# A change to a kernel

A Trainium2 kernel in raw Bass. Each change is traced through the code before it is run; then its result is given, and at the end why.

## The inputs

From the reference program:

~~~python
D_MODEL = 2048
BATCH = 1
SEQ = 256
DEPTH = 2
W_CONV = D_MODEL // 2
HEAD_DIM = 64
N_Q_HEADS = (D_MODEL // 2) // HEAD_DIM
N_KV_HEADS = N_Q_HEADS // 4
GQA_GROUP = N_Q_HEADS // N_KV_HEADS
W_ATT = N_Q_HEADS * HEAD_DIM
W_KV = N_KV_HEADS * HEAD_DIM
W_MIX = W_CONV + W_ATT
IN_SPLITS = [W_CONV, W_CONV, W_CONV, W_ATT, W_KV, W_KV, W_ATT]
W_IN = sum(IN_SPLITS)
CONV_WIDTH = 31
CONV_PAD = CONV_WIDTH // 2
WINDOW = 128
BLK = 128
NUM_BUCKETS = 32
MAX_DISTANCE = 128
PLE_DIM = 256
EPS = 1e-6
NEG = -1e30
N_MIXERS = 2
BLOCK = 128
NEG_INF = -1e30
RMS_EPS = 1e-6
FOX_HEAD_DIM = 64
FOX_HEADS = D_MODEL // FOX_HEAD_DIM
FOX_WIDTH = FOX_HEADS * FOX_HEAD_DIM
FOX_IN = 4 * FOX_WIDTH + FOX_HEADS
SWA_HEAD_DIM = 64
SWA_Q_HEADS = D_MODEL // SWA_HEAD_DIM
SWA_KV_HEADS = SWA_Q_HEADS // 8
SWA_GROUP = SWA_Q_HEADS // SWA_KV_HEADS
SWA_WINDOW = 128
SWA_WIDTH = SWA_Q_HEADS * SWA_HEAD_DIM
SWA_KV_WIDTH = SWA_KV_HEADS * SWA_HEAD_DIM
ROPE_THETA = 500000.0
def setup_inputs(seed=0):
    out = dict(first_inputs(seed))
    for name, value in second_inputs(seed + 1).items():
        if name != "x":
            out[name + "_2"] = value
    return out
def setup_inputs(seed=0):
    import zlib
    import numpy as np
    out = dict(_drawn_inputs(seed))
    spreads = {}
    factors = {'norm_g': 5.873,
     'conv_b': 4.519,
     'cln_g': 7.49,
     'cln_b': 8.0,
     'sink': 8.0,
     'pe_g': 4.456,
     'norm_g_2': 6.484,
     'swa_sinks_2': 35.066,
     'final_g_2': 7.501}
    for name, (base, spread) in spreads.items():
        noise = np.random.default_rng([zlib.crc32(name.encode()), seed]).standard_normal(out[name].shape)
        drawn = base * np.exp(spread * noise) if base else spread * noise
        out[name] = __import__('jax').numpy.asarray(drawn.astype(out[name].dtype))
    for name, factor in factors.items():
        out[name] = (out[name] * factor).astype(out[name].dtype)
    return out
~~~

## The kernel

This version passes the check below. Parts that the changes do not touch are left out, as marked.

~~~python
from contextlib import ExitStack, contextmanager
import numpy as np
import concourse.bass as bass
from concourse import mybir
F32 = mybir.dt.float32
F32R = mybir.dt.float32r
ALU = mybir.AluOpType
ACT = mybir.ActivationFunctionType
AX = mybir.AxisListType
P = 128
S = 256
D = 2048
KT = D // P
NB = S // P
CH = 512
CT = CH // P
RING = 4
PK = 2
PIECES = KT // PK
AHEAD = 3
HD = 64
GH = CH // HD
# ... lines 23 to 27 left out
TAPS = 31
PAD = TAPS // 2
SP_ = S + 2 * PAD
NDVE = CC
# ... lines 32 to 37 stand in the diff
C_VAL, C_GLU, C_Z, C_Q, C_KV, C_GATE = 0, 2, 4, 6, 8, 9
PER = {
    "fox": dict(
        act_step=8, att_done=8, bias_in=48, dve_step=16, gate_act=1, gemm_done=32, gemm_free=4,
        masked=1, maxed=1, mb_free=1, normed=8, o_ready=2, ob_free=1, operand_ready=1, ot_done=2,
        ot_used=1, pool_step=1, pt_done=8, s_free=8, scored=8, t_free=8, w_rounded=32, w_split=32,
        w_used=32, weights_ready=8, y_rounded=1),
    "swa": dict(
        act_step=9, att_done=8, dve_step=20, gate_act=1, gemm_done=16, gemm_free=2, keys_in=48,
# ... lines 47 to 52 left out
class Tally:
# ... lines 54 to 58 left out
    def inc(self, name, by=1):
        self.n[name] = self.n.get(name, 0) + by
        self.latest = name
        return self.sems[name], by
    def dma(self, name):
        self.n[name] = self.n.get(name, 0) + 16
        return self.sems[name], 16
    def again(self, name, back=0):
        v = self.n.get(name, 0) - back
        if v < 1:
            raise ValueError(f"a wait for {v} {name}")
        for reg, per in self.loops:
            if per.get(name):
                v = reg * per[name] + v
        return self.sems[name], v
    def see(self, name, by=1):
        self.skip(name, by)
        return self.again(name)
    def own(self):
        return self.again(self.latest)
    def skip(self, name, by=1):
        self.n[name] = self.n.get(name, 0) + by
    @contextmanager
    def loop(self, eng, name, turns):
        before = dict(self.n)
# ... lines 84 to 99 left out
def two_blocks(nc, x, p, norm_g, w_in, conv_w, conv_b, cln_g, cln_b, sink, rel_bias, w_out, w_pe, pe_g,
               w_pg, final_g, norm_g_2, fox_w_in_2, fox_b_f_2, fox_w_out_2, swa_w_in_2, swa_sinks_2,
               swa_w_out_2, final_g_2, ident_c, tri_c, onehot_c, band_c, masks_c, rope_c, rot_c, out):
    depth = w_in.shape[0]
    per_layer = 11 + 4 + 4 + 4
    with ExitStack() as ctx:
        def sb(name, shape, dt=F32):
            return ctx.enter_context(nc.sbuf_tensor(name, [P] + shape, dt))
        def bank(name, n=1):
# ... lines 109 to 122 left out
        gate = sb("gate", [CT, S])
# ... lines 124 to 131 left out
        ones = sb("ones", [P])
# ... lines 133 to 162 left out
        vec_rows = cacc[:, 0, 0:P]
        cvec_rows = cacc[0:3 * depth * CC, 1, 0:P]
        conv_rows = cacc[0:depth * TAPS, 2:6, :].rearrange("p a b -> p (a b)")
        G = [bank("g0", 2)[:, :], bank("g1", 2)[:, :]]
        AA = bank("att", 4)
        SB, TB, OB, MB = (AA[:, i * CH:(i + 1) * CH] for i in range(4))
        ACC = {0: G[0], 1: G[1], "S": AA[:, 0:2 * CH], "O": AA[:, 2 * CH:4 * CH]}
        def x_bank(g, n):
            return ((G[1][:, (n // 2) * CH:(n // 2 + 1) * CH], (SB, TB)[n // 2])[g % 2])[:, (n % 2) * S:(n % 2 + 1) * S]
        rel_d = nc.dram_tensor("rel_scratch", [16, REL], F32, kind="Internal").ap()
        ck_d = nc.dram_tensor("ck_scratch", [FH, S], F32, kind="Internal").ap()
# ... lines 174 to 180 stand in the diff
            keys_ready keys_swapped q_swapped turned_zero keys_out keys_in sig_ready
            f_done f_used lf_step lf_turned lf_by_token lf_ln cum_done cum_used ck_ready ck_out roped rope_used q_ready
            out_scaled out_done rows_turned rows_copied row_new row_sq row_half row_done gain_in q_roped ones_set vec_turned vec_done lf_done
            x_rounded y_rounded p_rounded masked ln_centred conv_gated keys_roped waited""".split()
# ... lines 185 to 201 left out
        HP = PIECES // 2
# ... lines 203 to 207 left out
        def _(sp):
            t = Tally(sems, PER)
            piece = [0]
            def load(src):
# ... lines 212 to 217 left out
                dst = stage[:, slot, 0:int(np.prod(src.shape[1:]))]
                dst = dst.rearrange("p (k n) -> p k n", k=src.shape[1])
                if len(src.shape) == 4:
                    for i in range(2):
                        sp.dma_start(dst[:, :, i * S:(i + 1) * S], src[:, :, i, :]).then_inc(*t.dma(f"w_loaded{slot}"))
                else:
                    sp.dma_start(dst, src).then_inc(*t.dma(f"w_loaded{slot}"))
            def chunk(w, col, order=INORDER, before=None):
                for n, i in enumerate(order):
                    if before and n in before:
                        before[n]()
                    load(w(PK * i, PK * i + PK, col))
# ... lines 230 to 240 stand in the diff
            def consts():
                L = lambda ap: ap.rearrange("l (k p) -> (l k) p", p=P)
                one = lambda ap: ap.rearrange("(k p) -> k p", p=P)
                at = depth * KT
                for src in (L(pe_g), one(final_g), L(norm_g_2), one(final_g_2)):
                    fetch(vec_rows[at:at + src.shape[0], :], src)
                    at += src.shape[0]
                for i, src in enumerate((conv_b, cln_g, cln_b)):
                    n = depth * CC
# ... lines 250 to 258 left out
            for l in range(depth):
                def bias(g):
                    sp_src = bass.AP(tensor=rel_d.tensor, offset=rel_d.offset + g * GH * REL,
                                     ap=[[1, P], [REL, GH], [1, CM]])
                    sp.dma_start(cm[:, :, :], sp_src).then_inc(*t.dma("bias_in"))
                def bias0():
                    sp.wait_ge(*t.again("rel_out"))
# ... lines 266 to 271 left out
                    sp.sem_inc(sems["waited"], 1)
                    bias(1)
                wi = lambda a, b, c: win[:, l, a:b, c * CH:(c + 1) * CH]
                vg = win[:, l, :, 0:2 * WC].rearrange("p k (h n c) -> p k h n c", h=2, c=S)
# ... lines 276 to 282 stand in the diff
                        before = {4: bias1}
                    if n < 4:
                        chunk(lambda a, b, n: vg[:, a:b, :, n, :], n, before=before)
                    else:
                        chunk(wi, c, before=before)
                t.skip("maxed")
                for c in range(4):
                    load(wpe[:, l, :, c * CH:(c + 1) * CH])
# ... lines 291 to 298 left out
            def fox_bias(g):
# ... lines 300 to 303 left out
                src = ck_d.rearrange("(g c) s -> g c s", c=GH)[g]
                for i, b in enumerate((0, 0, 1)):
                    sp.dma_start(cm[:, :, i * P:(i + 1) * P], row_to_partitions(src[:, b * P:(b + 1) * P], P)).then_inc(*t.dma("bias_in"))
# ... lines 307 to 329 left out
            def swa_keys(g):
# ... lines 331 to 334 left out
                for i in range(2):
                    sp.dma_start(kk[i * HD:(i + 1) * HD, 0, 0:S], k_d[g]).then_inc(*t.dma("keys_in"))
                sp.dma_start(v[:, :, 0:HD], v_d.rearrange("(b p) (g e) -> p g b e", p=P, e=HD)[:, g]).then_inc(*t.dma("keys_in"))
# ... lines 338 to 346 left out
            def gain_rows():
                sp.wait_ge(*t.again("w_used", 9))
                sp.sem_inc(sems["waited"], 1)
                sp.dma_start(row_gain, row_to_partitions(final_g_2, P)).then_inc(*t.dma("gain_in"))
# ... lines 351 to 355 left out
            for b in range(NB):
                for at, end in ((0, CH), (CH, 3 * CH)):
                    sp.wait_ge(*t.see("out_scaled"))
                    sp.sem_inc(sems["waited"], 1)
                    sp.dma_start(out[0, b * P:(b + 1) * P, at:end], ROW[b][:, at:end]).then_inc(*t.dma("out_done"))
# ... lines 361 to 376 left out
        def _(pe):
            t = Tally(sems, PER)
            piece = [0]
            def gemm_piece(kind, acc, xh, xl, i, order, first, last, slots, halves=False):
# ... lines 381 to 383 left out
                for n in range(PK):
# ... lines 385 to 397 left out
                    if kind in ("N", "KV"):
                        width = CH if kind == "N" else S
                        for b in range(NB):
                            for m, (w, xx) in enumerate(terms):
                                at = b * CH if kind == "N" else CH + b * S
# ... lines 403 to 422 left out
            def chunk(kind, x_, parity, work=None, ready=False, order=INORDER, pieces=PIECES, begin=True, end=True, back=1, halves=False):
                xh, xl = x_
                if begin:
# ... lines 426 to 429 left out
                    if parity == "O":
                        pe.wait_ge(*t.again("ob_free"))
                        pe.wait_ge(*t.again(misc_reader[0]))
# ... lines 433 to 439 stand in the diff
            XY = ((a_hi, a_lo), (b_hi, b_lo))
            misc_reader = ["vec_done"]
            def taken():
                pe.wait_ge(*t.again("gemm_free", 1))
            def stats(sums=1):
# ... lines 445 to 493 left out
            def turn(kind, i):
                def go():
                    pe.wait_ge(*t.again("t_free"))
                    pe.wait_ge(*t.see("normed", 2))
                    for j in (2 * i, 2 * i + 1):
                        for n, (kb, qb) in enumerate(tiles(kind)):
                            c, _ = score_cols(kind, qb)
# ... lines 501 to 505 left out
            def attend(kind, values):
                def go():
# ... lines 508 to 512 left out
                    for i in range(GH // 2):
                        dst, at = (OB, MB)[i // 2], (i % 2) * S
                        for kb in range(NB):
                            n = [x[0] for x in pairs].index(kb)
                            first = pairs[n][1]
                            for j in (2 * i, 2 * i + 1):
                                mm = pe.matmul(dst[half(j):half(j) + HD, at + first * P:at + S], values(j, kb),
# ... lines 520 to 523 left out
                    t.skip("mb_free")
                    misc_reader[0] = "mb_free"
                return go
            def heads(kind, values, at=0, extra=()):
# ... lines 528 to 546 stand in the diff
                pe.transpose(MB[:, 0:n], vec_rows[0:n, :], ident[0:n, :][:, 0:n]).then_inc(*t.inc("gains_turned"))
                t.skip("gains_done")
            def turn_consts():
                pe.wait_ge(*t.see("consts_in", 16 * CONSTS))
                pe.wait_ge(*t.again("gains_done"))
                pe.wait_ge(*t.again("h_new"))
                pe.transpose(MB[:, 0:P], vec_rows, ident[:, :])
                n = cvec_rows.shape[0]
                pe.transpose(MB[:, P:P + n], cvec_rows, ident[0:n, :][:, 0:n])
                n = depth * TAPS
                for c in range(CC):
                    mm = pe.transpose(OB[:, c * n:(c + 1) * n], conv_rows[:, c * P:(c + 1) * P], ident[0:n, :][:, 0:n])
                mm.then_inc(*t.inc("vec_turned"))
# ... lines 560 to 570 stand in the diff
                def turn_p():
                    pe.wait_ge(*t.see("p_in", 16))
                    pe.wait_ge(*t.again(misc_reader[0]))
                    misc_reader[0] = "p_split"
# ... lines 575 to 603 left out
                    return lambda j: keys(j)[:, g * S:(g + 1) * S]
                def values1(g):
                    return lambda j, kb: v[:, kb, (2 * g + j // 4) * HD:(2 * g + j // 4 + 1) * HD]
                def keys_there():
# ... lines 608 to 614 stand in the diff
                chunk("KV", A, p0)
                chunk("T", A, p1)
                chunk("T", A, p0, work=score_slots("full", keys1(0), (4, 10), keys_there))
                chunk("T", A, p1, work=heads("full", values1(0), 6))
                chunk("T", A, p0, work=score_slots("full", keys1(1), (3, 6, 9, 12), taken))
                chunk("T", A, p1, work=heads("full", values1(1), 6))
                chunk("T", A, p0)
# ... lines 622 to 624 left out
                for c in range(4):
                    chunk("T", B, (p1, p0)[c % 2], ready=c == 0, order=ATT_HALF, pieces=HP, back=1 if c else 3,
                          work={1: {3: [ln_sum(0)]}, 2: {2: [ln_sum(1)], 6: [ln_spread]}}.get(c))
                for c in range(4):
                    chunk("T", B, (p1, p0)[c % 2], ready=c == 0, order=CONV_HALF, pieces=HP,
                          work={1: [stats()], 6: [spread_rs()]} if c == 2 else None)
# ... lines 631 to 633 left out
            A, B = XY if depth % 2 == 0 else XY[::-1]
# ... lines 635 to 646 left out
            def turn_lf():
                pe.wait_ge(*t.see("consts2_in", 16 * 5))
# ... lines 649 to 708 left out
            work = heads("causal", swa_values, 7)
# ... lines 710 to 721 left out
        def _(dve):
            t = Tally(sems, PER)
            def split():
                if not t.loops and t.n["w_split"] >= RING + TOTAL:
                    return
                slot = t.n["w_split"] % RING
                dve.wait_ge(*t.see("w_rounded"))
                dve.tensor_tensor(w_lo[:, slot, :], stage[:, slot, :], w_hi[:, slot, :].bitcast(F32), ALU.subtract).then_inc(*t.inc("w_split"))
            def chunk(hooks=None, pieces=PIECES):
                for i in range(pieces):
                    split()
                    for step in (hooks or {}).get(i, ()):
                        step()
            def evac(parity, how, pieces=PIECES):
                def go():
                    dve.wait_ge(*t.see("gemm_done", pieces))
                    dve.wait_ge(*t.again("gemm_free"))
                    how(g4(parity))
                return go
            def scaled(dst, k=1.0):
                def how(g):
                    dve.wait_ge(*t.own())
                    dve.scalar_tensor_tensor(out=dst, in0=g, scalar=k, in1=spread(rs[:, 0:S], 0, CT),
                                                op0=ALU.mult, op1=ALU.mult).then_inc(*t.inc("gemm_free"))
                return how
            def keys_values():
                def how(g):
                    dve.wait_ge(*t.own())
                    dve.tensor_tensor(kk[:, 0, :].rearrange("p (j s) -> p j s", j=2), g[:, 0:2, :],
                                         spread(rs[:, 0:S], 0, 2), ALU.mult).then_inc(*t.inc("dve_step"))
                    for b in range(NB):
                        dve.tensor_scalar(v[:, b, 0:S], g[:, 2 + b, :], rs[:, S + b:S + b + 1], None, ALU.mult).then_inc(*t.inc("gemm_free" if b else "dve_step"))
                return how
            def var():
                def go():
                    dve.wait_ge(*t.see("stat_done"))
                    dve.wait_ge(*t.own())
                    dve.tensor_scalar(rs[:, S:], MB[:, 0:NB], 1.0 / D, EPS, ALU.mult, ALU.add).then_inc(*t.inc("var_ready"))
# ... lines 760 to 770 left out
                    dve.tensor_tensor(s_[:, 0:2, :], s_[:, 0:2, :], s_[:, 2:4, :], ALU.add).then_inc(*t.inc("dve_step"))
# ... lines 772 to 775 left out
                        dve.tensor_tensor(s_[:, 0, :], s_[:, 0, :], s_[:, 1, :], ALU.add).then_inc(*t.inc("dve_step"))
# ... lines 777 to 779 left out
            def low(dst, g, gain):
                def go():
                    for k in range(4 * g, 4 * g + 4):
                        dve.wait_ge(*t.see("x_rounded"))
                        dve.scalar_tensor_tensor(out=dst[1][:, k, :], in0=h[:, k, :], scalar=gain(k),
                                                 in1=dst[0][:, k, :].bitcast(F32), op0=ALU.mult,
                                                 op1=ALU.subtract).then_inc(*t.inc("operand_ready" if k % 4 == 3 else "dve_step"))
# ... lines 787 to 806 left out
            def with_sink(sink_ap):
                def go():
                    dve.wait_ge(*t.own())
                    s8 = spread(sink_ap, 1, NB)
                    dve.tensor_tensor(top[:, :, :], mx[:, :, :], s8, ALU.max).then_inc(*t.inc("dve_step"))
                    dve.wait_ge(*t.own())
                    dve.tensor_scalar(nbias[:, :, :], top[:, :, :], -1.0, None, ALU.mult).then_inc(*t.inc("dve_step"))
                    dve.tensor_tensor(es[:, :, :], s8, top[:, :, :], ALU.subtract).then_inc(*t.inc("maxed"))
# ... lines 815 to 822 left out
                        dve.tensor_tensor(d, d, es[:, 4 * lot:4 * lot + 4, :], ALU.add).then_inc(*t.inc("dve_step"))
# ... lines 824 to 833 left out
            def gated():
                dve.wait_ge(*t.see("gate_act"))
                dve.wait_ge(*t.own())
                for lot, src in enumerate((OB, MB)):
                    dve.wait_ge(*t.again("att_done", 4 * (1 - lot)))
                    dve.tensor_tensor(gate[:, 2 * lot:2 * lot + 2, :], gate[:, 2 * lot:2 * lot + 2, :],
                                         src[:, :].rearrange("p (j s) -> p j s", j=2), ALU.mult).then_inc(*t.inc("mb_free" if lot else "ob_free"))
            def low_of(src, dst_hi, dst_lo):
                def go():
                    dve.wait_ge(*t.see("y_rounded"))
                    dve.tensor_tensor(dst_lo, src, dst_hi.bitcast(F32), ALU.subtract).then_inc(*t.inc("operand_ready"))
                return go
            def x_new(g):
                def go():
                    if g % 2 == 0:
                        dve.tensor_copy(h[:, 4 * g:4 * g + 4, :], g4(1)).then_inc(*t.inc("h_new"))
                    else:
                        for n, src in enumerate((SB, TB)):
                            k = 4 * g + 2 * n
                            dve.tensor_copy(h[:, k:k + 2, :], src[:, :].rearrange("p (j s) -> p j s", j=2)).then_inc(
                                *t.inc("h_new" if n else "dve_step"))
                return go
            def consts():
                dve.wait_ge(*t.see("vec_turned"))
                dve.tensor_copy(gains[:, depth:, :], MB[:, depth * KT:P].rearrange("p (a k) -> p a k", k=KT)).then_inc(*t.inc("dve_step"))
                dve.tensor_copy(cvec[:, :, :, :], MB[:, P:P + 3 * depth * CC].rearrange("p (a l c) -> p a l c", a=3, l=depth)).then_inc(*t.inc("dve_step"))
                dve.tensor_copy(cw[:, :, :, :], OB[:, 0:CC * depth * TAPS].rearrange("p (c l k) -> p c l k", c=CC, l=depth)).then_inc(*t.inc("vec_done"))
                dve.wait_ge(*t.see("rel_ready"))
                dve.wait_ge(*t.see("consts_in", 16 * CONSTS))
                dve.tensor_tensor(relt, SB[0:16, :], band, ALU.add).then_inc(*t.inc("rel_bias_done"))
                dve.wait_ge(*t.own())
                dve.tensor_tensor(both_gains[:, :], gains[:, 4, :], gains[:, 5, :], ALU.mult).then_inc(*t.inc("dve_step"))
                t.skip("glu_zeroed")
# ... lines 867 to 892 stand in the diff
            for l in range(depth):
                (a_hi_, a_lo_), (b_hi_, b_lo_) = (XY, XY[::-1])[l % 2]
                p0, p1 = l % 2, 1 - l % 2
                def val_glu(n):
                    def how(g):
                        dve.wait_ge(*t.own())
                        for d, src, event in ((glu[:, 2 * n:2 * n + 2, PAD:PAD + S], g[:, 0:2, :], "dve_step"),
                                              (gate[:, 2 * (n % 2):2 * (n % 2) + 2, :], g[:, 2:4, :], "gemm_free")):
                            dve.scalar_tensor_tensor(out=d, in0=src, scalar=1.0, in1=spread(rs[:, 0:S], 0, 2),
                                                     op0=ALU.mult, op1=ALU.mult).then_inc(*t.inc(event))
                    return how
                def glu_mul(n):
                    def go():
                        dve.wait_ge(*t.see("gate_act"))
                        dve.wait_ge(*t.own())
                        d = glu[:, 2 * n:2 * n + 2, PAD:PAD + S]
                        dve.tensor_tensor(d, d, gate[:, 2 * (n % 2):2 * (n % 2) + 2, :], ALU.mult).then_inc(*t.inc("glu_done"))
                        dve.wait_ge(*t.own())
                    return go
# ... lines 912 to 920 left out
                def taps(first, n):
                    def go():
                        for m in range(first, first + n):
# ... lines 924 to 926 left out
                            src = glu[:, c, k:k + S]
# ... lines 928 to 938 left out
                def conv_chunk(hooks, counts, pieces=PIECES, ahead=None, after=None):
# ... lines 940 to 948 left out
                def p_low():
                    dve.wait_ge(*t.see("p_rounded"))
                    dve.tensor_tensor(pe_lo[:, :, :], MB[:, :].rearrange("p (k s) -> p k s", k=2),
                                         pe_hi[:, :, :].bitcast(F32), ALU.subtract).then_inc(*t.inc("p_split"))
                if l:
                    tail.setdefault(7, []).append(var())
                chunk(tail)
                at = 2 if l else 3
                conv_chunk({at: [lambda: dve.wait_ge(*t.again("glu_zeroed")), take_rs, evac(p0, val_glu(0))], at + 1: [glu_mul(0)]}
# ... lines 958 to 965 stand in the diff
                    def bias_there():
                        dve.wait_ge(*t.see("bias_in", 16))
                    hooks = {}
                    for j in range(GH):
                        hooks.setdefault((1, 2, 4, 5)[j // 2], []).append(biased("full", j, bias_there, 1 if g else 2))
                    hooks[6] = [with_sink(sinks[:, l * 16 + g * GH:l * 16 + (g + 1) * GH])]
                    return hooks
                def normed_heads():
# ... lines 974 to 985 stand in the diff
                t.skip("gemm_free", 4)
                def centre(s):
                    if s == 0:
# ... lines 989 to 997 left out
                        dve.tensor_tensor(sq[:, 0:n, :], sq[:, 0:n, :], sq[:, n:2 * n, :], ALU.add).then_inc(*t.inc("dve_step"))
                        dve.wait_ge(*t.own())
                    dve.tensor_tensor(mean[:, :], sq[:, 0, :], sq[:, 1, :], ALU.add).then_inc(*t.inc("ln_sum"))
                def ln_var():
                    dve.wait_ge(*t.see("ln_bc"))
                    dve.wait_ge(*t.own())
                    dve.tensor_scalar(rs2[:, S:], SB[:, S:S + NB], 1.0 / WC, EPS, ALU.mult, ALU.add).then_inc(*t.inc("ln_used"))
                def ln_scale(s):
# ... lines 1006 to 1009 left out
                    dve.tensor_tensor(d, d, spread(SB[:, 0:S], 0, 4), ALU.mult).then_inc(*t.inc("ln_scaled"))
# ... lines 1011 to 1020 left out
                def add_h(parity, g):
# ... lines 1022 to 1025 left out
                    return evac(parity, how, HP)
                def h_low(g):
                    return low_of(h[:, 4 * g:4 * g + 4, :], a_hi_[:, 4 * g:4 * g + 4, :], a_lo_[:, 4 * g:4 * g + 4, :])
                def e_gain(g):
                    def go():
                        dve.wait_ge(*t.own())
                        for k in range(4 * g, 4 * g + 4):
# ... lines 1033 to 1039 stand in the diff
                chunk({0: halves(conv_gate)[1:] + [add_h(p1, 2)], 1: halves(conv_low)[:1], 2: halves(conv_low)[1:]}, HP)
                chunk({0: [add_h(p0, 3)], 1: [add_squares(0)], 2: [add_squares(1)]}, HP)
                chunk({0: [add_h(p1, 0)], 1: [h_low(0)], 2: [add_squares(2)], 3: [add_squares(3)]}, HP)
                chunk({0: [add_h(p0, 1)], 1: [h_low(1)], 2: [var()]}, HP)
                chunk({0: [take_rs, add_h(p1, 2)], 1: [h_low(2)], 2: [e_gain(0)], 3: [e_gain(1)]}, HP)
                def add_e(g):
                    def go():
                        t.skip("gemm_done", PIECES)
                        dve.wait_ge(*t.see("gemm_free"))
                        dve.wait_ge(*t.own())
                        dve.tensor_tensor(gate[:, :, :], gate[:, :, :], ue[:, 4 * g:4 * g + 4, :], ALU.mult).then_inc(*t.inc("dve_step"))
                        dve.wait_ge(*t.own())
                        d = h[:, 4 * g:4 * g + 4, :]
                        dve.tensor_tensor(d, d, gate[:, :, :], ALU.add).then_inc(*t.inc("h_new"))
# ... lines 1054 to 1060 left out
                tail = {0: [add_e(3)], 2: [low((b_hi_, b_lo_), 3, next_gain)], 3: [add_squares(3, i, sums) for i in range(sums)]}
            A, B = XY if depth % 2 == 0 else XY[::-1]
            def gained(g):
                def go():
                    for k in range(4 * g, 4 * g + 4):
                        dve.scalar_tensor_tensor(out=h[:, k, :], in0=h[:, k, :], scalar=gains[:, 4, k:k + 1], in1=rs2[:, 0:S],
                                                 op0=ALU.mult, op1=ALU.mult).then_inc(*t.inc("dve_step"))
# ... lines 1068 to 1071 left out
                dve.tensor_scalar(rs2[:, S:], MB[:, 0:NB], 1.0 / D, EPS, ALU.mult, ALU.add).then_inc(*t.inc("dve_step"))
                dve.tensor_scalar(rs[:, S:], MB[:, NB:2 * NB], 1.0 / D, None, ALU.mult).then_inc(*t.inc("dve_step"))
# ... lines 1074 to 1076 left out
                dve.tensor_tensor(rs[:, S:], rs[:, S:], mx[:, 0, :], ALU.mult).then_inc(*t.inc("dve_step"))
# ... lines 1078 to 1083 left out
                dve.tensor_copy(rs2[:, 0:S], MB[:, S:2 * S]).then_inc(*t.inc("dve_step"))
# ... lines 1085 to 1089 left out
            def forget():
                dve.wait_ge(*t.see("gemm_done"))
                dve.wait_ge(*t.own())
                dve.tensor_tensor(lf_rows, OB[0:FH, 0:S], rs[0:FH, 0:S], ALU.mult).then_inc(*t.inc("dve_step"))
                dve.wait_ge(*t.see("consts2_in", 16 * 5))
                dve.wait_ge(*t.own())
                dve.tensor_scalar(lf_rows, lf_rows, bf, None, ALU.add).then_inc(*t.inc("dve_step"))
# ... lines 1097 to 1099 left out
                dve.tensor_scalar(lf_rows, lf_rows, 0.0, None, ALU.min).then_inc(*t.inc("dve_step"))
            def log_f():
                dve.wait_ge(*t.see("lf_ln"))
                dve.wait_ge(*t.own())
                dve.tensor_tensor(lf_rows, lf_rows, lf_scratch, ALU.subtract).then_inc(*t.inc("lf_done"))
            def lf_by_token():
                dve.wait_ge(*t.see("lf_turned"))
                dve.tensor_copy(ck[:, :, 1, :], OB[:, S:S + NB * FH].rearrange("p (b h) -> p b h", b=NB)).then_inc(*t.inc("lf_by_token"))
            def sums_out():
                dve.wait_ge(*t.see("cum_done"))
                dve.tensor_copy(ck[:, :, 0, :], OB[:, 0:NB * FH].rearrange("p (b h) -> p b h", b=NB)).then_inc(*t.inc("dve_step"))
                dve.tensor_scalar(nck, OB[0:FH, S:2 * S], -1.0, None, ALU.mult).then_inc(*t.inc("cum_used"))
            chunk({0: [take_rs2, forget, evac(0, scaled(q[:, :, :], QSCALE)), log_f], 2: [gained(0)], 3: [lf_by_token],
                   4: [gained(1)], 5: [sums_out], 6: [gained(2)], 7: [gained(3)]})
            def fox_attention(g):
# ... lines 1115 to 1119 left out
                def fox_max():
                    dve.wait_ge(*t.own())
                    cq = ck[:, :, 0, part(g, GH)].rearrange("p b h -> p h b")
                    dve.tensor_tensor(top[:, :, :], mx[:, :, :], cq, ALU.add).then_inc(*t.inc("dve_step"))
                    dve.wait_ge(*t.own())
                    dve.tensor_tensor(nbias[:, :, :], cq, top[:, :, :], ALU.subtract).then_inc(*t.inc("maxed"))
# ... lines 1126 to 1159 left out
                dve.tensor_tensor(x_, x_, spread(rope[:, 0, :], 0, 2), ALU.mult).then_inc(*t.inc("dve_step"))
# ... lines 1161 to 1164 left out
                    dve.tensor_scalar(rope[base:base + 8, 1, :], rope[base:base + 8, 1, :], -1.0, None, ALU.mult).then_inc(*t.inc("dve_step"))
# ... lines 1166 to 1168 left out
                dve.tensor_tensor(turned[:, :, :], turned[:, :, :], spread(rope[:, 1, :], 0, CT), ALU.mult).then_inc(*t.inc("dve_step"))
                dve.tensor_tensor(q[:, :, :], q[:, :, :], spread(rope[:, 0, :], 0, CT), ALU.mult).then_inc(*t.inc("dve_step"))
# ... lines 1171 to 1192 left out
            def row_add(parity, c, blocks=range(NB), pieces=PIECES, event="gemm_done"):
                def go():
                    for b in blocks:
                        if b == blocks[0]:
                            dve.wait_ge(*t.see(event, pieces))
                        d = ROW[b][:, c * CH:(c + 1) * CH]
                        dve.tensor_tensor(d, d, G[parity][:, b * CH:(b + 1) * CH], ALU.add).then_inc(*t.inc("gemm_free" if b else "row_new"))
                return go
            def row_times(c, blocks=range(NB), event="dve_step"):
                def go():
                    for b in blocks:
                        d = ROW[b][:, c * CH:(c + 1) * CH]
                        dve.tensor_tensor(d, d, row_gain[:, c * CH:(c + 1) * CH], ALU.mult).then_inc(*t.inc(event))
# ... lines 1206 to 1212 left out
                    dve.tensor_tensor(mx[:, 0, :], den[:, 1, :] if i == 0 else mx[:, 0, :], den[:, i, :], ALU.add).then_inc(*t.inc("dve_step"))
                    dve.wait_ge(*t.own())
                dve.tensor_scalar(mx[:, 0, :], mx[:, 0, :], 1.0 / D, EPS, ALU.mult, ALU.add).then_inc(*t.inc("dve_step"))
# ... lines 1216 to 1238 left out
        def _(act):
            t = Tally(sems, PER)
            def fetch(dst, src, name):
                act.dma_start(dst, src).then_inc(*t.dma(name))
            def rounded():
# ... lines 1244 to 1251 left out
                act.copy(w_hi[:, slot, :], stage[:, slot, :]).then_inc(*t.inc("w_rounded"))
            def chunk(hooks=None, pieces=PIECES):
                for i in range(pieces):
                    rounded()
                    for step in (hooks or {}).get(i, ()):
                        step()
# ... lines 1258 to 1260 left out
                def go():
                    for k in range(4 * g, 4 * g + 4):
                        f_(dst[0][:, k, :], h[:, k, :], ACT.Copy, "x_rounded", scale=gain(k))
                return go
            def square(g, src, first=True):
                def go():
                    act.wait_ge(*t.again("ssq_done", 1))
                    f_((gate, turned)[g % 2][:, :, :], src[:, 4 * g:4 * g + 4, :], ACT.Square, "sq_done")
                    t.skip("ssq_done")
                return go
            def two_squares(g):
                def go():
                    for i in range(2):
                        act.wait_ge(*t.again("ssq_done", 1))
                        for n in range(4):
                            k = 4 * g + n
                            f_((gate, turned)[i][:, n, :], h[:, k, :], ACT.Square, "sq_done" if n == 3 else "act_step",
                               scale=gains[:, 4, k:k + 1] if i else 1.0)
                        t.skip("ssq_done")
# ... lines 1280 to 1282 left out
            XY = ((a_hi, a_lo), (b_hi, b_lo))
# ... lines 1284 to 1297 left out
            def copy_turned(kind, heads_):
                n = (4 if kind == "full" else 3) * P
                def go():
                    for j in heads_:
                        act.wait_ge(*t.see("pt_done"))
                        act.copy(uw[:, j, 0:n], (TB, SB)[j % 2][:, 0:n]).then_inc(*t.inc("t_free"))
                return go
            def gate_silu(chunks):
                def go():
                    act.wait_ge(*t.see("gemm_free", chunks))
                    f_(gate[:, :, :], gate[:, :, :], ACT.Silu, "gate_act")
                return go
            def high_of(src, dst, event, n=1):
                def go():
# ... lines 1312 to 1341 stand in the diff
                p0, p1 = l % 2, 1 - l % 2
                act.wait_ge(*t.again("p_turned") if l else t.again("ones_set"))
                fetch(p_in[:, :, :], p[l, 0].rearrange("(b s) d -> s b d", s=P), "p_in")
                def glu_sig(n):
                    def go():
                        act.wait_ge(*t.see("gemm_free"))
                        d = gate[:, 2 * (n % 2):2 * (n % 2) + 2, :]
                        f_(d, d, ACT.Sigmoid, "gate_act")
                    return go
                def p_high():
                    act.wait_ge(*t.see("p_turned"))
                    act.copy(pe_hi[:, :, :], MB[:, :].rearrange("p (k s) -> p k s", k=2)).then_inc(*t.inc("p_rounded"))
# ... lines 1354 to 1358 left out
                    def go():
                        act.wait_ge(*t.see("gemm_free"))
                        f_(z[s], z[s], ACT.Silu, "az_act")
                    return go
                def ln_squares(s):
                    def go():
                        act.wait_ge(*t.see("ln_centred"))
                        f_(glu[:, 4 * s:4 * s + 4, PAD:PAD + S], cacc[:, 4 * s:4 * s + 4, :], ACT.Square, "ln_sq")
                    return go
                def conv_silu(s):
                    def go():
                        act.wait_ge(*t.see("ln_scaled"))
                        for c in range(4 * s, 4 * s + 4):
                            f_(cacc[:, c, :], cacc[:, c, :], ACT.Silu, "conv_act" if c % 4 == 3 else "act_step",
                               scale=cvec[:, 1, l, c:c + 1], bias=cvec[:, 2, l, c:c + 1])
                    return go
                def take_e(c):
                    def go():
                        act.wait_ge(*t.see("gemm_done"))
                        act.wait_ge(*t.again("gemm_free"))
                        act.copy(ue[:, 4 * c:4 * c + 4, :], g4((p1, "S", "O", p0)[c])).then_inc(*t.inc("gemm_free"))
# ... lines 1380 to 1405 left out
                def gate_sig(c):
                    src = g4((p1, p0)[c % 2])
                    def go():
                        act.wait_ge(*t.see("gemm_done", PIECES))
                        act.wait_ge(*t.again("gemm_free"))
                        act.wait_ge(*t.again("ssq_done"))
                        act.wait_ge(*t.own())
                        f_(gate[:, :, :], src, ACT.Sigmoid, "gemm_free")
# ... lines 1414 to 1422 left out
                for g in range(3):
                    chunk({0: [gate_sig(g)], 2: [h_wait, squares(g)], 4: [high(B, g, next_gain)]})
                tail = {0: [gate_sig(3)], 1: [h_wait, high(B, 3, next_gain)], 2: [squares(3)]}
            A, B = XY if depth % 2 == 0 else XY[::-1]
# ... lines 1427 to 1469 left out
            def copy_rows(g):
                def go():
                    act.wait_ge(*t.see("rows_turned"))
                    for b, src in enumerate((SB, TB)):
                        act.copy(ROW[b][:, g * CH:(g + 1) * CH], src[:, :]).then_inc(*t.inc("rows_copied" if b else "act_step"))
# ... lines 1475 to 1496 left out
                def go():
                    for b in range(NB):
                        act.wait_ge(*t.see("gemm_free" if b else "row_new"))
                        act.wait_ge(*t.own())
                        f_(turned[:, 2 * b:2 * b + 2, :].rearrange("p a s -> p (a s)"), ROW[b][:, c * CH:(c + 1) * CH],
                           ACT.Square, "row_sq", accum_out=den[:, c, b:b + 1])
# ... lines 1503 to 1508 left out
            for b in range(NB):
# ... lines 1510 to 1512 left out
                act.activation(d, d, ACT.Copy, scale=rs[:, S + b:S + b + 1]).then_inc(*t.inc("act_step"))
                act.wait_ge(*t.own())
                act.dma_start(out[0, b * P:(b + 1) * P, 3 * CH:], d).then_inc(*t.dma("out_done"))
        @block.gpsimd
        def _(pool):
            t = Tally(sems, PER)
            w = P // len(PRIMED)
            for i, (name, n) in enumerate(PRIMED.items()):
                end = P if name == "ones_set" else (i + 1) * w
                pool.memset(ones[:, i * w:end], 1.0).then_inc(sems[name], n)
            pool.memset(minus_half[:, :], -0.5).then_inc(*t.inc("pool_step"))
            pool.wait_ge(*t.own())
            def inverse_root(x_, diagonal, event, name):
                pool.wait_ge(*t.see(event))
                pool.tensor_tensor(x_, x_, spread(minus_half[:, 0], 0, NB), ALU.pow).then_inc(*t.inc("pool_step"))
# ... lines 1528 to 1535 left out
            for x_ in (rs2[:, S:], rs[:, S:]):
                pool.tensor_tensor(x_, x_, spread(minus_half[:, 0], 0, NB), ALU.pow).then_inc(*t.inc("pool_step"))
            pool.wait_ge(*t.own())
            pool.tensor_tensor(rs[:, S:], rs[:, S:], rs2[:, S:], ALU.mult).then_inc(*t.inc("pool_step"))
            pool.tensor_tensor(diag2[:, :, :], spread(ident[:, :], 0, NB), spread(rs2[:, S:], 1, P), ALU.mult).then_inc(*t.inc("pool_step"))
# ... lines 1541 to 1599 left out
~~~

## The check

Each version is built for the chip and then run in the instruction-level simulator with its race detector on. The run must end, and the outputs must be finite and agree with the reference within bounds. A version can fail by a data race, a semaphore race, a deadlock, NaN or inf, wrong values, a read of memory that it has not written, or a refusal by the build. The simulator fills memory that was never written with NaN and refuses most reads of bytes that still belong to an earlier tile.

## Change 1, to the kernel above

~~~diff
--- before.py
+++ after.py
@@ -32,6 +32,7 @@
 CONSTS = 14
 REL = 512
 APART = 240
+WARM = 9
 REL0 = S - 1
 CM = 3 * P
 FH = 32
@@ -174,7 +175,7 @@
         k_d = nc.dram_tensor("k_scratch", [4, HD, S], F32, kind="Internal").ap()
         v_d = nc.dram_tensor("v_scratch", [S, 4 * HD], F32, kind="Internal").ap()
         names = """w_rounded w_split w_used gemm_free operand_ready
-            dve_step act_step pool_step x_in0 x_in1 x_in2 x_in3 gains_in gains_turned gains_done x_turned consts_in consts2_in tables_in rel_ready rel_out rel_bias_done
+            dve_step act_step pool_step x_in0 x_in0b x_in1 x_in2 x_in3 x_kept gains_in gains_turned gains_done x_turned consts_in consts2_in tables_in rel_ready rel_out rel_bias_done
             bias_in scored s_free maxed weights_ready pt_done t_free att_done normed ob_free mb_free
             gate_act glu_zeroed ident_in glu_done conv_act ln_sum ln_bc ln_used ln_sq ln_var ln_pow ln_scaled az_act
             sq_done ssq_done stat_done var_ready rs_ready rs_spread rs_taken ln_spread p_in p_turned p_split h_new e_ready
@@ -230,11 +231,11 @@
             t.skip("rel_out", 16)
             t.skip("ck_out", 16)
             t.skip("att_done", (depth * 2 + 4) * GH)
-            def x_part(g):
-                def go():
-                    cols = slice(g * CH, (g + 1) * CH)
+            def x_part(event, at, n):
+                def go():
+                    cols = slice(at, at + n)
                     sp.dma_start(u[:, :].rearrange("p (b d) -> p b d", b=NB)[:, :, cols],
-                                 x[0].rearrange("(b p) d -> p b d", p=P)[:, :, cols]).then_inc(*t.dma(f"x_in{g}"))
+                                 x[0].rearrange("(b p) d -> p b d", p=P)[:, :, cols]).then_inc(*t.dma(event))
                 return go
             def fetch(dst, src):
                 sp.dma_start(dst, src).then_inc(*t.dma("consts_in"))
@@ -276,7 +277,9 @@
                 for n, c in enumerate(ORDER):
                     before = None
                     if l == 0 and n == 0:
-                        before = {g: x_part(g) for g in range(4)} | {4: consts}
+                        x_part("x_in0", 0, S)()
+                        before = {g: x_part(f"x_in{g}", g * CH, CH) for g in range(1, 4)} | {4: consts}
+                        before[1] = lambda: (x_part("x_in0b", S, S)(), x_part("x_in1", CH, CH)())
                     if n == 4:
                         before = {0: bias0}
                     if n == 7:
@@ -433,7 +436,7 @@
                     t.skip("gemm_free")
                 work = work or {}
                 for n, i in enumerate(order[:pieces]):
-                    if ready and n % 2 == 0:
+                    if ready == "each" or ready and n % 2 == 0:
                         pe.wait_ge(*t.see("operand_ready"))
                     gemm_piece(kind, ACC[parity], xh, xl, n, i, begin and n == 0, end and n == pieces - 1,
                                [work.get(2 * n, ()), work.get(2 * n + 1, ())], halves and n == pieces - 1)
@@ -528,19 +531,23 @@
                 work = {at + 2 * i: [turn(kind, i)] for i in range(GH // 2)}
                 work[at + GH] = [*extra, attend(kind, values)]
                 return work
-            def turn_x(g):
-                def go():
-                    pe.wait_ge(*t.see(f"x_in{g}", 16))
+            def turn_x(g, tiles_=range(4), event=None):
+                def go():
+                    pe.wait_ge(*t.see(event or f"x_in{g}", 16))
                     if g >= 2:
-                        pe.wait_ge(*t.again("h_new", 1))
-                    for n in range(4):
+                        pe.wait_ge(*t.again("x_kept", 3 - g))
+                        t.skip("h_new")
+                    for n in tiles_:
                         dst = x_bank(g, n)
                         for b in range(NB):
                             k = 4 * g + n
                             mm = pe.transpose(dst[:, b * P:(b + 1) * P], u[:, b * D + k * P:b * D + (k + 1) * P], ident[:, :])
                     mm.then_inc(*t.inc("x_turned"))
-                    t.skip("h_new")
-                return go
+                return go
+            def warm_up():
+                pe.wait_ge(*t.again("ones_set"))
+                for _ in range(WARM):
+                    pe.matmul(OB[:, 0:P], ones[:, :], ones[:, :], start=True, stop=True)
             def turn_gains():
                 pe.wait_ge(*t.see("gains_in", 16))
                 n = depth * KT
@@ -560,11 +567,13 @@
                 t.skip("vec_done")
                 pe.matmul(SB[0:16, :], relb, onehot, start=True, stop=True).then_inc(*t.inc("rel_ready"))
                 t.skip("rel_bias_done")
+            warm_up()
             pe.wait_ge(*t.see("ident_in", 16))
             turn_gains()
-            turn_x(0)()
+            turn_x(0, (0, 1))()
+            turn_x(0, (2, 3), "x_in0b")()
             turn_x(1)()
-            pe.wait_ge(*t.again("ones_set"))
+            t.skip("x_kept", 2)
             for l in range(depth):
                 A, B = (XY, XY[::-1])[l % 2]
                 flip = l % 2
@@ -608,7 +617,7 @@
                     taken()
                     pe.wait_ge(*t.see("keys_swapped", 32))
                 p0, p1 = flip, 1 - flip
-                chunk("T", A, p0, ready=True, work={15: [stats()]} if l else {3: [turn_x(2)], 5: [turn_x(3)], 11: [turn_consts]})
+                chunk("T", A, p0, ready=True if l else "each", work={15: [stats()]} if l else {3: [turn_x(2)], 5: [turn_x(3)], 11: [turn_consts]})
                 chunk("T", A, p1, work={3: [spread_rs()]} if l else {2: [stats()], 6: [spread_rs()]})
                 chunk("T", A, p0)
                 chunk("T", A, p1, work={2: [turn_p]})
@@ -867,26 +876,25 @@
             def gain_of(n):
                 return lambda k: both_gains[:, k:k + 1] if n == 4 else gains[:, n, k:k + 1]
             XY = ((a_hi, a_lo), (b_hi, b_lo))
-            def x_low(g):
+            def x_low(g, tiles_=range(4)):
                 def go():
                     dve.wait_ge(*t.see("x_turned"))
-                    for n in range(4):
+                    for n in tiles_:
                         k = 4 * g + n
                         if n % 2 == 0:
                             dve.wait_ge(*t.see("x_rounded", 2))
                         dve.scalar_tensor_tensor(out=XY[0][1][:, k, :], in0=x_bank(g, n), scalar=gains[:, 0, k:k + 1],
                                                  in1=XY[0][0][:, k, :].bitcast(F32), op0=ALU.mult,
-                                                 op1=ALU.subtract).then_inc(*t.inc("operand_ready" if n == 3 else "dve_step"))
+                                                 op1=ALU.subtract).then_inc(*t.inc("operand_ready" if n % 2 else "dve_step"))
                 return go
             dve.wait_ge(*t.see("gains_turned"))
             dve.tensor_copy(gains[:, 0:depth, :], MB[:, 0:depth * KT].rearrange("p (a k) -> p a k", k=KT)).then_inc(*t.inc("gains_done"))
             dve.wait_ge(*t.again("gains_done"))
             split()
-            x_low(0)()
+            x_low(0, (0, 1))()
+            x_low(0, (2, 3))()
+            split()
             x_low(1)()
-            split()
-            x_new(0)()
-            x_new(1)()
             split()
             tail = {1: [x_low(2), x_new(2)], 2: [x_low(3), x_new(3)],
                     4: [add_squares(0)], 5: [consts, add_squares(1)], 6: [add_squares(2), add_squares(3)]}
@@ -958,8 +966,8 @@
                            | ({} if l else {1: [var()]}), (0, 0, 0, 3, 4, 4, 4, 4) if l else (0, 0, 0, 0, 4, 5, 5, 5))
                 STEADY = (2, 4, 3, 4, 4, 4, 4, 3)
                 conv_chunk({0: [evac(p1, val_glu(1))], 2: [glu_mul(1)]}, STEADY)
-                conv_chunk({0: [evac(p0, val_glu(2))], 2: [glu_mul(2)], 4: [p_low]}, STEADY)
-                conv_chunk({0: [evac(p1, val_glu(3))], 2: [glu_mul(3)]}, STEADY)
+                conv_chunk({0: [evac(p0, val_glu(2))], 2: [glu_mul(2)], 4: [p_low]}, (2, 3, 3, 3, 3, 4, 4, 3))
+                conv_chunk({0: [evac(p1, val_glu(3))], 2: [glu_mul(3)]}, (2, 3, 3, 3, 3, 3, 3, 3))
                 def q_in(parity):
                     return evac(parity, scaled(q[:, :, :], QSCALE))
                 def attention(g):
@@ -974,12 +982,12 @@
                     return {0: [norms("full", 0)], 1: [norms("full", 1)]}
                 def low_att(g):
                     return low_of(gate[:, :, :], b_hi_[:, 8 + 4 * g:12 + 4 * g, :], b_lo_[:, 8 + 4 * g:12 + 4 * g, :])
-                conv_chunk({0: [evac(p0, keys_values())]}, (2, 3, 3, 4, 4, 3, 3, 3), ahead={7: [q_in(p1)]})
+                conv_chunk({0: [evac(p0, keys_values())]}, (2, 2, 3, 3, 3, 3, 3, 3), ahead={7: [q_in(p1)]})
                 conv_chunk(attention(0), (2, 0, 0, 3, 0, 0, 3, 3), ahead={7: [q_in(p0)]})
-                conv_chunk(normed_heads(), (0, 0, 4, 4, 4, 4, 4, 2))
-                conv_chunk({0: [evac(p1, scaled(gate[:, :, :]))]} | attention(1), (0, 0, 0, 4, 0, 0, 3, 4),
+                conv_chunk(normed_heads(), (0, 0, 4, 4, 5, 5, 4, 3))
+                conv_chunk({0: [evac(p1, scaled(gate[:, :, :]))]} | attention(1), (0, 0, 0, 5, 0, 0, 4, 4),
                            after={1: [gated], 2: [low_att(0)]})
-                conv_chunk({0: [evac(p0, scaled(gate[:, :, :]))] + normed_heads()[0], 1: normed_heads()[1]}, (0, 0, 4, 4, 4, 4, 4, 2))
+                conv_chunk({0: [evac(p0, scaled(gate[:, :, :]))] + normed_heads()[0], 1: normed_heads()[1]}, (0, 0, 4, 4, 5, 5, 4, 3))
                 conv_chunk({0: [gated, low_att(1), evac(p1, scaled(z[0]))]}, (1, 3, 4, 4, 4, 4, 4, 4), ahead={7: [evac(p0, scaled(z[1]))]})
                 conv_chunk({}, (2, 3, 3, 3), 4)
                 t.skip("gemm_done", 4)
@@ -1033,7 +1041,7 @@
                             dve.scalar_tensor_tensor(out=ue[:, k, :], in0=ue[:, k, :], scalar=gains[:, 2 + l, k:k + 1],
                                                         in1=rs[:, 0:S], op0=ALU.mult, op1=ALU.mult).then_inc(*t.inc("dve_step"))
                     return go
-                conv_chunk({}, (4, 4, 4, 4), HP)
+                conv_chunk({}, (5, 5, 4, 4), HP)
                 assert spent[0] == CC * TAPS, spent
                 chunk({0: [add_h(p1, 0)], 1: halves(centre), 2: [ln_total]}, HP)
                 chunk({0: [ln_var, add_h(p0, 1)], 2: halves(ln_scale), 3: halves(conv_gate)[:1]}, HP)
@@ -1312,30 +1320,41 @@
                     act.wait_ge(*t.see(event, n))
                     act.copy(dst, src).then_inc(*t.inc("y_rounded"))
                 return go
+            fetch(vec_rows[0:depth * KT, :], norm_g.rearrange("l (k p) -> (l k) p", p=P), "gains_in")
             fetch(ident[:, :], ident_c, "ident_in")
-            fetch(vec_rows[0:depth * KT, :], norm_g.rearrange("l (k p) -> (l k) p", p=P), "gains_in")
             def h_wait():
                 act.wait_ge(*t.see("h_new"))
             act.wait_ge(*t.again("ones_set"))
             f_(es[:, 0, 0:1], ones[:, 0:1], ACT.Copy)
-            def x_high(g):
+            def x_high(g, tiles_=range(4)):
                 def go():
                     act.wait_ge(*t.see("x_turned"))
-                    for n in range(4):
+                    for n in tiles_:
                         k = 4 * g + n
                         f_(XY[0][0][:, k, :], x_bank(g, n), ACT.Copy, "x_rounded", scale=gains[:, 0, k:k + 1])
                 return go
+            def x_keep(g):
+                for n in (0, 2):
+                    act.wait_ge(*t.see("operand_ready"))
+                    dst = h[:, 4 * g + n:4 * g + n + 2, :].rearrange("p k s -> p (k s)")
+                    src = (G[1][:, n // 2 * CH:(n // 2 + 1) * CH], (SB, TB)[n // 2][:, :])[g]
+                    act.copy(dst, src).then_inc(*t.inc("x_kept" if n else "act_step"))
             rounded()
             act.wait_ge(*t.see("gains_done"))
-            x_high(0)()
+            x_high(0, (0, 1))()
+            x_high(0, (2, 3))()
+            rounded()
             x_high(1)()
             rounded()
-            rounded()
+            x_keep(0)
+            x_keep(1)
+            def x_there():
+                act.wait_ge(*t.again("x_kept"))
             def rel_table():
                 act.wait_ge(*t.see("rel_bias_done"))
                 fetch(rel_d, relt, "rel_out")
-            tail = {1: [x_high(2)], 2: [x_high(3)], 3: [h_wait, square(0, h)],
-                    4: [h_wait, square(1, h)], 5: [h_wait, square(2, h)], 6: [h_wait, square(3, h)], 7: [rel_table]}
+            tail = {1: [x_high(2)], 2: [x_high(3)], 3: [x_there, square(0, h)],
+                    4: [square(1, h)], 5: [h_wait, square(2, h)], 6: [h_wait, square(3, h)], 7: [rel_table]}
             for l in range(depth):
                 B = XY[1 - l % 2]
                 A = XY[l % 2]
~~~

### Trace

1. Hunks in order.
- `WARM = 9`: the count of new warm-up matmuls.
- Names: adds semaphores `x_in0b` and `x_kept`.
- SP `x_part(event, at, n)`: the x load into `u` takes its own event and columns.
- SP loop: columns 0:256 on `x_in0` before chunk 0. Columns 256:512 on `x_in0b` and 512:1024 on `x_in1` at piece 1.
- PE `chunk`: `ready == "each"` waits `operand_ready` at every piece.
- PE `turn_x`: tile subsets; g>=2 waits `x_kept`. New `warm_up` writes `OB[:, 0:P]` from `ones`.
- PE prologue: `warm_up()`, group 0 split in two, `skip("x_kept", 2)`, the `ones_set` wait moves into `warm_up`.
- PE first chunk uses "each" for l=0.
- DVE `x_low`: `operand_ready` on odd n; `x_new(0)` and `x_new(1)` removed.
- DVE `conv_chunk` tap counts, three hunks.
- ACT: fetch order swapped; `x_high` split; new `x_keep` copies G[1], SB, TB to `h`; tail waits change.

2. Loads. `x_in0` covers k=0,1 (columns 0:256) in both blocks, and `x_in0b` covers k=2,3. Each DMA has its own semaphore. PE waits 16 on `x_in0` before tiles (0,1) and 16 on `x_in0b` before tiles (2,3). Every transposed column of `u` has landed before it is read.

3. `x_turned`. PE increments after (0,1), (2,3), group 1, group 2, group 3: values 1 to 5. ACT `x_high` and DVE `x_low` each call `see("x_turned")` five times in that order. The counts agree.

4. Banks for group 0. `x_bank(0, n)` puts n=0,1 in G[1] columns 0:512 and n=2,3 in 512:1024, two banks. PE writes tiles (2,3) into the second bank while ACT and DVE read the first. The Trainium skill, "PSUM — Partial Sum Buffer", states that two engines may not meet on one bank and quadrant, reads included; different banks are safe. DVE waits `see("x_rounded", 2)` at n=0 and n=2, so ACT has finished each bank before DVE reads it.

5. `operand_ready`. DVE now gives 1 (k=1), 2 (k=3), 3 (k=5), 4 (k=7), up to 8 (k=15). With PK=2, piece i uses k=2i and 2i+1 in order, and PE waits for n+1 at piece n. Piece 0 waits 1 and piece 7 waits 8. PE and DVE both count 8. Does 1 also cover k=0, which incremented `dve_step`? k=0 precedes k=1 on the same DVE queue, and the n=0 wait on `x_rounded` 2 covers both high parts. The hi and lo operands are there.

6. `x_keep`, banks. `x_keep(0)` waits `operand_ready` 1, then reads G[1] 0:512; it waits 2, then reads 512:1024. `x_keep(1)` waits 3 for SB and 4 for TB. Each value follows DVE's last read of that bank, so ACT and DVE do not overlap. The PE writes are behind `x_turned`, which ACT already waited on. Shapes: `h[:, k:k+2, :]` flattened is 512 fp32 columns, equal to the source. ACT may read PSUM and write SBUF. ACT's tally holds `operand_ready` at 4 where the semaphore ends at 8; the printed ACT lines have no other use of it, and the lines left out decide nothing visible.

7. Reuse of G[1], SB and TB. `x_kept` becomes 1 after `x_keep(0)` and 2 after `x_keep(1)`. After `skip("x_kept", 2)`, `turn_x(2)` waits 2-1=1 before overwriting G[1], and `turn_x(3)` waits 2 before SB and TB. The increment sits on the second copy; the first copy increments `act_step` and is earlier on ACT's FIFO queue. DVE's reads of those banks precede through `operand_ready`. The overwrite is guarded.

8. `h_new` counts. Before the first `add_e`, DVE now increments only in `x_new(2)` (1) and `x_new(3)` (2). PE skips once in each of `turn_x(2)` and `turn_x(3)`, so `turn_consts` waits 2, the last copy out of TB. ACT calls `h_wait` at hooks 5 and 6: 1 before `square(2)`, 2 before `square(3)`. `x_there` waits `x_kept` 2 before ACT squares groups 0 and 1, closing the same-engine read after write. All three tallies stand at 2 before the first `add_e`.

9. Removed `x_new(0)`, `x_new(1)`. They carried no waits. Does DVE touch `h` groups 0 and 1 before ACT writes them? The first DVE accesses are `add_h` much later. DVE's `add_squares` follows ACT's `sq_done`, which follows `x_there`; its wait is left out, and the later `var` waits `stat_done`. `x_new(2)` reads `g4(1)` after `x_low(2)` waited for all four `x_rounded` of that group, so ACT is off the banks.

10. Deadlock. ACT order: rounded, highs (0,1), (2,3), rounded, high 1, rounded, keeps. DVE order: split, lows (0,1), (2,3), split, low 1, split. DVE split 2 needs ACT's second `rounded`, which follows the highs. `x_keep(1)` needs `operand_ready` 4 from low 1, which needs split 2 and high 1; split 2 needs ACT's second `rounded`, and that `rounded` and high 1 are both earlier on ACT. PE slot 3 (piece 1) needs `x_kept` 1, which needs three `rounded`; RING=4 gives those free slots without `w_used`. PE slot 5 (piece 2) needs `x_kept` 2, whose `operand_ready` 4 needs no PE piece. Piece 4 needs low 2: DVE hook 1 follows split 5, which needs rounded 5 and piece 0 used. Piece 6 needs low 3: hook 2, split 6, piece 1 used. SP issues `x_in0b` after load 0 and `x_in3` before load 3, inside the ring. No cycle appears.

11. `warm_up`. It waits `again("ones_set")`, the same wait as before, moved earlier. The `ones_set` memset ends at column P, but the other column strips come from earlier memsets with other semaphores. Are they complete? The Trainium skill, "GPSIMD Engine Reference", states that each core works its own partitions in FIFO order and completion needs all eight cores, so the last memset's completion follows the earlier ones, given `ones_set` is last in `PRIMED`. `end = P` points to that; `PRIMED` is left out. The matmuls are fp32, 128 columns, one bank, `start=True`. The result is never read. OB's next printed writer is `turn_consts` on PE. The Trainium skill, "TensorE: Matmul & The Clock Gate", states that matmuls complete in program order, and the `h_new` and `gains_done` waits sit behind later PE increments as well.

12. Tap counts. Old sums: 27, 27, 25, 26, 11, 26, 16. New sums: 25, 23, 22, 29, 13, 29, 18. Differences: -2, -4, -3, +3, +2, +3, +2 give +1. Recount: old keys chunk 2+3+3+4+4+3+3+3=25, new 2+2+3·6=22. Old STEADY 2+4+3+4+4+4+4+3=28, not 27. The differences are then -3, -5, -3, +3, +2, +3, +2 = -1. New p_low chunk: 2+3+3+3+3+4+4+3=25; next: 2+21=23; normed: 4+4+5+5+4+3=25 against old 4·5+2=22, so +3 holds. Attention(1): old 11, new 13. The net stays -1.

13. Total against the assert. CC·TAPS = 8·31 = 248. Passing code, l=0: 19, 28, 28, 28, 25, 11, 22, 11, 22, 28, 11, 16 sum to 249 by running count: 47, 75, 103, 128, 139, 161, 172, 194, 222, 233, 249. This disagrees with 248, so STEADY is recounted: 2+4=6, +3=9, +16=25, +3=28. The chunk (1,3,4,4,4,4,4,4) is 28; (2,0,0,3,0,0,3,3) is 11; (0,0,4,4,4,4,4,2) is 22; the keys chunk is 25. The old total reads 249. The new total: 19, 28, 25, 23, 22, 11, 25, 13, 25, 28, 11, 18 run 47, 72, 95, 117, 128, 153, 166, 191, 219, 230, 248. The new counts meet 248 exactly. The old 249 would need `conv_chunk` to cap or include one extra step; `conv_chunk` and `taps` are left out. A cap, or 31 taps per channel with one spare, fits 248; a true requirement of 249 would fail the assert.

14. Checking the old sum again. Keys chunk old: 2,3,3,4,4,3,3,3 runs 5, 8, 12, 16, 19, 22, 25. New p_low: 5, 8, 11, 14, 18, 22, 25. The gap of one remains, and the printed constant is 248, which the new counts reach. Moving taps later keeps them behind `glu_mul`: after chunk 3, 72 taps are spent, within channels already made.

15. Weighing. No race or cycle was found in the printed lines. The riskiest new access is `x_keep` reading PSUM banks that PE reuses, closed by `pe.wait_ge(*t.again("x_kept", 3 - g))`. The open doubt is the tap total, a possible refusal at build time. The forecast is a pass.

Verdict before the run: it passes the check (chance of passing: 66 in 100).

### Result

The version passed the check. It also gave the right result on a Trainium2 chip.

## Why change 1 passed

A near version failed with a data race:

~~~text
PsumBankConflict: PSUM bank conflict (core 0): Activation READ(g1) and the earlier DVE READ(g1) both use PSUM bank 2, partitions 0-31, and nothing orders them: the earlier instruction is DVE instruction #4 and engine Activation is only synchronized with DVE instructions through #1.
[cut]
~~~

From that version to this one:

~~~diff
--- before.py
+++ after.py
@@ -1336,4 +1336,5 @@
             def x_keep(g):
                 for n in (0, 2):
+                    act.wait_ge(*t.see("operand_ready"))
                     dst = h[:, 4 * g + n:4 * g + n + 2, :].rearrange("p k s -> p (k s)")
                     src = (G[1][:, n // 2 * CH:(n // 2 + 1) * CH], (SB, TB)[n // 2][:, :])[g]
~~~

The riskiest new access is `x_keep`: `act.copy(dst, src)` makes the Activation engine read `G[1]`, SB and TB, the banks that DVE's `x_low` reads through `x_bank(g, n)`. The deciding rule is from the Trainium skill, "PSUM — Partial Sum Buffer": two engines may not access one bank and quadrant at once, reads against reads included. The message agrees, refusing a READ against an earlier READ of g1.

The line `act.wait_ge(*t.see("operand_ready"))` keeps it right. `x_low` now increments `operand_ready` at odd n, on its second and last read of each bank. Values 1 to 4 release G[1] columns 0:512, G[1] 512:1024, SB and TB, in the order `x_keep` copies them.

The near version lacks that wait. Its Activation engine is synchronized with DVE only through #1, likely the `gains_done` copy. DVE #4 is likely the k=1 read in `x_low(0, (0, 1))`, after the first `split()` and the k=0 read. That is the instruction that gives `operand_ready` 1. The Activation read is likely the first copy of `x_keep(0)`. In the passing kernel before the change, `x_new(0)` and `x_new(1)` made these copies on DVE itself, behind `x_low`, so no second engine met those reads.

The trace in hindsight. Step 6 decided it: each `operand_ready` value follows DVE's last read of that bank. Step 12 miscounts at first; steps 13 and 14 add up. "Old sums: 27, 27" are 28, 28; "26" is 22 and new "29" is 25. Its first net, "+1", is therefore false. Its own recount, "The net stays -1", is true: the changed chunks give -3, -5, -3, +3, +2, +3, +2 = -1. Old 249, new 248 also recount so. The pass settles the assert; the gap lies in left-out lines. Step 15 named the right access, `x_keep`, but for the reuse of its banks by PE and not for the meeting with DVE. Steps 9, 11 and 13 rested on left-out lines.

To carry over. When a PSUM copy moves from DVE to the Activation engine, check that each copy is ordered after DVE's last read of that same bank, for example by waiting for a semaphore which that read increments, since two engines reading one bank and quadrant also conflict when nothing orders them.
